# A change to a kernel

A Trainium2 kernel in Tile for eight cores. Each change is traced through the code before it is run; then its result is given, and at the end why.

## The reference

~~~python
import jax, jax.numpy as jnp
from jax import lax
import numpy as np
D_MODEL = 2048
BATCH = 1
SEQ = 256
DEPTH = 1
D_MIX = D_MODEL
D_FOX = D_MIX // 2
D_HGRN = D_MIX - D_FOX
FOX_HEADS = 8
FOX_HEAD_DIM = D_FOX // FOX_HEADS
HGRN_EXPAND = 128
HGRN_HEADS = D_HGRN // HGRN_EXPAND
HGRN_DV = D_HGRN // HGRN_HEADS
D_FF = 5632
CONV_WIDTH = 3
PLE_DIM = 256
Q_BLOCK = 128
CHUNK = 64
EPS = 1e-6
OFF_FOX_K = D_FOX
OFF_FOX_V = 2 * D_FOX
OFF_FOX_F = 3 * D_FOX
OFF_HG_Q = OFF_FOX_F + FOX_HEADS
OFF_HG_F = OFF_HG_Q + D_HGRN
OFF_HG_I = OFF_HG_F + D_HGRN
OFF_HG_G = OFF_HG_I + D_HGRN
N_IN = OFF_HG_G + D_HGRN
kernel_name = 'fox_hgrn2_parallel_hybrid_block'
def rms_norm(x, g):
    xf = x.astype(jnp.float32)
    y = xf * lax.rsqrt(jnp.mean(xf * xf, axis=-1, keepdims=True) + EPS)
    return (y * g.astype(jnp.float32)).astype(x.dtype)
def forgetting_attention(q, k, v, f_logit):
    b, s, h, dh = q.shape
    scale = dh ** -0.5
    c = jnp.cumsum(jax.nn.log_sigmoid(f_logit.astype(jnp.float32)), axis=1).transpose(0, 2, 1)
    qh = q.transpose(0, 2, 1, 3)
    kh = k.transpose(0, 2, 1, 3)
    vh = v.transpose(0, 2, 1, 3)
    outs = []
    for blk in range(s // Q_BLOCK):
        q0 = blk * Q_BLOCK
        q1 = q0 + Q_BLOCK
        logits = jnp.einsum('bhqd,bhkd->bhqk', qh[:, :, q0:q1], kh[:, :, :q1]).astype(jnp.float32) * scale
        logits = logits + c[:, :, q0:q1, None] - c[:, :, None, :q1]
        causal = (q0 + jnp.arange(Q_BLOCK))[:, None] >= jnp.arange(q1)[None, :]
        probs = jax.nn.softmax(jnp.where(causal, logits, -jnp.inf), axis=-1)
        outs.append(jnp.einsum('bhqk,bhkd->bhqd', probs.astype(v.dtype), vh[:, :, :q1]))
    o = jnp.concatenate(outs, axis=2)
    return o.transpose(0, 2, 1, 3).reshape(b, s, h * dh)
def hgrn2_recurrence(q, k, v, log_f):
    b, s, h, dk = q.shape
    dv = v.shape[-1]
    n = s // CHUNK
    def to_chunks(t):
        return t.astype(jnp.float32).reshape(b, n, CHUNK, h, t.shape[-1]).transpose(1, 0, 3, 2, 4)
    tri = jnp.arange(CHUNK)[:, None] >= jnp.arange(CHUNK)[None, :]
    def step(state, xs):
        qc, kc, vc, gc = xs
        cum = jnp.cumsum(gc, axis=2)
        o_inter = jnp.einsum('bhtk,bhkv->bhtv', qc * jnp.exp(cum), state)
        rel = jnp.where(tri[:, :, None], cum[:, :, :, None, :] - cum[:, :, None, :, :], -jnp.inf)
        scores = jnp.einsum('bhtk,bhsk,bhtsk->bhts', qc, kc, jnp.exp(rel))
        o_intra = jnp.einsum('bhts,bhsv->bhtv', scores, vc)
        last = cum[:, :, -1:, :]
        new_state = jnp.exp(last[:, :, 0, :])[..., None] * state + jnp.einsum('bhsk,bhsv->bhkv', kc * jnp.exp(last - cum), vc)
        return new_state, o_inter + o_intra
    state0 = jnp.zeros((b, h, dk, dv), jnp.float32)
    _, o = lax.scan(step, state0, (to_chunks(q), to_chunks(k), to_chunks(v), to_chunks(log_f)))
    return o.transpose(1, 0, 3, 2, 4).reshape(b, s, h, dv).astype(q.dtype)
def hgrn_lower_bounds(w_lb):
    cum = jnp.cumsum(jax.nn.softmax(w_lb.astype(jnp.float32), axis=0), axis=0)
    return cum - cum[0:1]
def token_mixer(h, w_in, b_f, lb, g_o, w_out):
    b, s, _ = h.shape
    z = h @ w_in
    fox_shape = (b, s, FOX_HEADS, FOX_HEAD_DIM)
    q_a = z[..., :OFF_FOX_K].reshape(fox_shape)
    k_a = z[..., OFF_FOX_K:OFF_FOX_V].reshape(fox_shape)
    v_a = z[..., OFF_FOX_V:OFF_FOX_F].reshape(fox_shape)
    f_a = z[..., OFF_FOX_F:OFF_HG_Q] + b_f
    y_fox = forgetting_attention(q_a, k_a, v_a, f_a)
    hg_shape = (b, s, HGRN_HEADS, HGRN_EXPAND)
    hv_shape = (b, s, HGRN_HEADS, HGRN_DV)
    q_b = z[..., OFF_HG_Q:OFF_HG_F]
    f_b = z[..., OFF_HG_F:OFF_HG_I].astype(jnp.float32)
    i_b = z[..., OFF_HG_I:OFF_HG_G]
    g_b = z[..., OFF_HG_G:]
    log_f = jnp.logaddexp(jnp.log(lb), jnp.log1p(-lb) + jax.nn.log_sigmoid(f_b))
    k_b = (1.0 - lb) * jax.nn.sigmoid(-f_b)
    o_b = hgrn2_recurrence(q_b.reshape(hg_shape), k_b.reshape(hg_shape), i_b.reshape(hv_shape), log_f.reshape(hg_shape))
    o_b = rms_norm(o_b, g_o) * jax.nn.silu(g_b.reshape(hv_shape))
    y = jnp.concatenate([y_fox, o_b.reshape(b, s, D_HGRN)], axis=-1)
    return y @ w_out
def conv_ffn(h, w_up, conv_w, conv_b, w_down):
    s = h.shape[1]
    u = h @ w_up
    u_pad = jnp.pad(u, ((0, 0), (CONV_WIDTH - 1, 0), (0, 0)))
    u = sum(conv_w[j] * u_pad[:, j:j + s] for j in range(CONV_WIDTH)) + conv_b
    gate, up = jnp.split(u, 2, axis=-1)
    return (jax.nn.silu(gate) * up) @ w_down
def setup_float32(seed: int = 0) -> dict:
    key = jax.random.key(0)
    ks = jax.random.split(key, 20)
    f32 = jnp.float32
    def nrm(k, shape, fan_in):
        return jax.random.normal(k, shape, f32) * fan_in ** -0.5
    def gain(k, shape):
        return 1.0 + 0.01 * jax.random.normal(k, shape, f32)
    return {
        'x': jax.random.normal(ks[0], (BATCH, SEQ, D_MODEL), f32),
        'p': jax.random.normal(ks[1], (DEPTH, BATCH, SEQ, PLE_DIM), f32),
        'g_mix_pre': gain(ks[2], (DEPTH, D_MODEL)),
        'w_in': nrm(ks[3], (DEPTH, D_MODEL, N_IN), D_MODEL),
        'b_fox_f': jax.random.uniform(ks[4], (DEPTH, FOX_HEADS), f32, minval=1.0, maxval=4.0),
        'w_hgrn_lb': 0.1 * jax.random.normal(ks[5], (DEPTH, D_HGRN), f32),
        'g_hgrn_out': gain(ks[6], (DEPTH, HGRN_DV)),
        'w_out': nrm(ks[7], (DEPTH, D_MIX, D_MODEL), D_MIX),
        'g_mix_post': gain(ks[8], (DEPTH, D_MODEL)),
        'g_ffn_pre': gain(ks[9], (DEPTH, D_MODEL)),
        'w_up': nrm(ks[10], (DEPTH, D_MODEL, 2 * D_FF), D_MODEL),
        'conv_w': nrm(ks[11], (DEPTH, CONV_WIDTH, 2 * D_FF), CONV_WIDTH),
        'conv_b': 0.01 * jax.random.normal(ks[12], (DEPTH, 2 * D_FF), f32),
        'w_down': nrm(ks[13], (DEPTH, D_FF, D_MODEL), D_FF),
        'g_ffn_post': gain(ks[14], (DEPTH, D_MODEL)),
        'g_ple_in': gain(ks[15], (DEPTH, D_MODEL)),
        'w_ple_gate': nrm(ks[16], (DEPTH, D_MODEL, D_MODEL), D_MODEL),
        'w_ple_proj': nrm(ks[17], (DEPTH, PLE_DIM, D_MODEL), PLE_DIM),
        'g_ple_post': gain(ks[18], (DEPTH, D_MODEL)),
    }
def reference_float32(x, p, g_mix_pre, w_in, b_fox_f, w_hgrn_lb, g_hgrn_out, w_out, g_mix_post,
              g_ffn_pre, w_up, conv_w, conv_b, w_down, g_ffn_post,
              g_ple_in, w_ple_gate, w_ple_proj, g_ple_post):
    lbs = hgrn_lower_bounds(w_hgrn_lb)
    h = x
    for i in range(DEPTH):
        mix = token_mixer(rms_norm(h, g_mix_pre[i]), w_in[i], b_fox_f[i], lbs[i], g_hgrn_out[i], w_out[i])
        h = h + rms_norm(mix, g_mix_post[i])
        ff = conv_ffn(rms_norm(h, g_ffn_pre[i]), w_up[i], conv_w[i], conv_b[i], w_down[i])
        h = h + rms_norm(ff, g_ffn_post[i])
        e = p[i] @ w_ple_proj[i]
        gate = jax.nn.sigmoid(rms_norm(h, g_ple_in[i]) @ w_ple_gate[i])
        h = h + rms_norm(e * gate, g_ple_post[i])
    return h
_drawn_inputs = setup_float32
def setup_float32(seed=0):
    import zlib
    import numpy as np
    out = dict(_drawn_inputs(seed))
    spreads = {}
    factors = {'g_mix_pre': 3.495,
     'g_hgrn_out': 34.377,
     'g_mix_post': 35.768,
     'g_ffn_pre': 40.4,
     'conv_b': 41.867,
     'g_ffn_post': 184.293,
     'g_ple_in': 175.018,
     'g_ple_post': 200.0}
    for name, (base, spread) in spreads.items():
        noise = np.random.default_rng([zlib.crc32(name.encode()), seed]).standard_normal(out[name].shape)
        drawn = base * np.exp(spread * noise) if base else spread * noise
        out[name] = __import__('jax').numpy.asarray(drawn.astype(out[name].dtype))
    for name, factor in factors.items():
        out[name] = (out[name] * factor).astype(out[name].dtype)
    return out
def setup_inputs():
    return {k: jnp.asarray(v).astype(jnp.bfloat16) for k, v in setup_float32(0).items()}
def reference(**inputs):
    out = reference_float32(**{k: v.astype(jnp.float32) for k, v in inputs.items()})
    return jax.tree.map(lambda v: v.astype(jnp.bfloat16), out)
~~~

## The kernel

This version passes the check below. Parts that the changes do not touch are left out, as marked.

~~~python
import numpy as np
import concourse.bass as bass
from concourse import mybir
from concourse.libnrt import PhysicalAddress, get_dma_mask_from_physical, logical_to_physical_core_id
ACTF = mybir.ActivationFunctionType
ALU = mybir.AluOpType
AX = mybir.AxisListType
BF = mybir.dt.bfloat16
HF = mybir.dt.float16
F32 = mybir.dt.float32
EPS = 1e-6
D = 2048
G8 = [list(range(8))]
HS = (64, 32, 16, 8, 4, 2, 1)
def input_shard_spec():
    a = ("core_a", "core_b", "hbm")
    c = ("hbm", "core_a", "core_b")
    return {
        "x": (None, None, "hbm"),
        "w_in": (None, "hbm", None),
        "g_mix_pre": (None, "hbm"),
        "w_out": (None, None, c),
        "w_down": (None, a, None),
        "w_ple_gate": (None, None, c),
        "w_ple_proj": (None, None, c),
        "g_mix_post": (None, c),
        "g_ffn_pre": (None, c),
        "g_ffn_post": (None, c),
        "g_ple_in": (None, c),
        "g_ple_post": (None, c),
    }
def _constants():
    t = np.arange(128)
    s = t[:, None]
    cols = [s > t]
    for h in HS:
        mid = t - t % (2 * h) + h - 1
        lower = (t % (2 * h)) < h
        cols.append(np.where(lower, (s > t) & (s <= mid), (s > mid) & (s <= t)))
    cols.append(s <= t)
    s32, t32 = np.arange(128)[:, None] % 32, np.arange(32)[None, :]
    for h in HS[2:]:
        same = (s32 // (2 * h)) == (t32 // (2 * h))
        cols.append(same & (s32 % (2 * h) < h) & (t32 % (2 * h) >= h))
    cols.append(s32 == t32)
    cols.append(np.where(s < t, -1e30, 0.0))
    return np.concatenate(cols, axis=1).astype(mybir.dt.np(BF))
def kernel(tc, ins, outs):
    nc = tc.nc
    pid = nc.sync.partition_id()
    E = mybir.EngineType
    with (
        tc.sbuf_pool(name="sb", bufs=1) as sb,
        tc.sbuf_pool(name="wk", bufs=2) as wk,
        tc.psum_pool(name="ps", bufs=1) as pp,
        tc.manual_schedule(engines={E.PE, E.Activation, E.DVE, E.Pool, E.SP}),
    ):
        _body(tc, nc, ins, outs, pid, sb, wk, pp)
def _body(tc, nc, ins, outs, pid, sb, wk, pp):
    act, vec, pool, pe, sp = nc.scalar, nc.vector, nc.gpsimd, nc.tensor, nc.sync
    share = {"fs00": "Yh0", "fs01": "Yf0", "fs10": "Yh1", "fs11": "Yf1", "fr00": "w_k", "fr01": "w_hg",
             "fr10": "w_v", "fr11": "x", "HP00": "w_hf", "HP01": "w_if", "HP10": "w_hq", "HP11": "w_q", "OT0": "EK", "OT1": "EQ", "HG": "EB",  "w_mx": "hT",
             "w_g": "w_o", "aT0": "prod", "uc0": "cst", "cb0": "snd0", "cb1": "snd1", "cb2": "snd2",
             "mg_m0": "r_hf", "mg_m1": "r_hq", "h_m0": "gg", "h_m1": "ge", "mg_f0": "r_k", "mg_f1": "r_hg",
             "h_f0": "r_v", "h_f1": "r_if", "t_z0": "gs", "t_z1": "ro", "u_z0": "r_q", "u_z1": "rB", "z0": "zt", "z1": "ab",
             "t_q": "t_hq", "t_k": "t_hq", "t_hg": "t_hq"}
    def S(name, shape, dt=BF):
        return sb.tile(shape, dt, name=name, tag=share.get(name, name))
    def W(name, shape, dt=BF):
        return wk.tile(shape, dt, name=name)
    def P(bank, name, shape, dt=F32):
        return pp.tile(shape, dt, name=name, tag=f"b{bank}")
    def mm(out, lhsT, rhs, start, stop):
        return pe.matmul(out, lhsT, rhs, start=start, stop=stop, skip_group_check=True)
    def after(inst, other):
        tc.add_manual_dep(inst.ins, other.ins.name,
                          mybir.DependencyInfo(mybir.DependencyClass.Sync, mybir.DependencyReason.DATA),
                          reason="placed by hand")
    slot_of = [(j % 4) * 2 + j // 4 for j in range(8)]
    epst = S("epst", [128, 1], F32)
    vec.memset(epst[:], EPS)
    def rsqrt(out, ssum, n):
        act.activation(out, ssum, ACTF.Ln, scale=1.0 / n, bias=epst[:])
        act.activation(out, out, ACTF.Exp, scale=-0.5)
    pair = pid // 2
    x = S("x", [128, 2, 1024])
    xsrc = ins["x"][0].rearrange("(a p) f -> p a f", p=128)
    for a in range(2):
        act.dma_start(out=x[:, a, :], in_=xsrc[:, a, :])
    act.preload_act_table_set("natural_log_exp_and_others")
    gv = S("gv", [13, 128])
    sp.dma_start(out=gv[0:8, :], in_=ins["g_mix_pre"][0].rearrange("(k f) -> k f", f=128))
    const = nc.inline_tensor(_constants(), name="mix_consts")
    cst = S("cst", list(const.shape))
# ... lines 95 to 97 left out
    c_cau = cst[:, 1344:1472]
    win = ins["w_in"][0].rearrange("(kt p) n -> p kt n", p=128)
    def load_in(name, off, gate=None, n=256):
        t = S(name, [128, 8, n])
        d = sp.dma_start(out=t[:, :, 0:256], in_=win[:, :, bass.ds(pair * 256 + off, 256)])
        if gate is not None:
            after(d, gate)
        return t
    w_hf = load_in("w_hf", 4104)
    w_hq = load_in("w_hq", 3080)
    mine = {e: e.partition_id() % 2 for e in (act, vec)}
    other = {e: (e.partition_id() + 1) % 2 for e in (act, vec)}
    ident = S("ident", [128, 128])
    pool.memset(ident[:], 1.0)
    pool.affine_select(ident[:], ident[:], pattern=[[1, 128]], base=0, channel_multiplier=-1,
                       compare_op=ALU.is_equal, fill=0.0)
    identf = S("identf", [128, 128], F32)
    pool.tensor_copy(identf[:], ident[:])
    identh = S("identh", [128, 128], HF)
    pool.tensor_copy(identh[:], ident[:])
    onec = S("onec", [128, 256])
# ... lines 119 to 122 left out
    def warm(bank, n):
        pw = P(bank, "pwarm", [128, 256])
        for _ in range(n):
            mm(pw[:], c_one, onec[:], True, True)
    AT = S("AT", [128, 2, 128], HF)
    pool.memset(AT[:], 0.0)
    Yh = [S(f"Yh{b}", [128, 8, 128], HF) for b in range(2)]
    Yf = [S(f"Yf{b}", [128, 8, 128], HF) for b in range(2)]
    STm = [S(f"STm{b}", [128, 8, 3], F32) for b in range(2)]
    H = [S(f"H{b}", [128, 8, 256], HF) for b in range(2)]
    fs = [[S(f"fs{b}{p}", [128, 8, 128]) for p in range(2)] for b in range(2)]
    def gather(cc, sem, dst, src):
        send(cc, sem, dst, src)()
    def send(cc, sem, dst, src):
        inc = cc.remote_dma_broadcast_einops(dst, src, remote_sem=sem, repeat="R p f -> S p R f")
        return lambda: cc.wait_inc(sem, inc, acquire=[dst])
    names = ("ss", "hf", "hq", "if", "q", "k", "hg", "v")
    width = {"ss": 2, "if": 258}
    recv = {n: S("r_" + n, [128, width.get(n, 256)], F32) for n in names}
    flat = [t[:] for t in Yh + Yf] + [STm[0][:], STm[1][:], H[0][:], H[1][:]] + [recv[n][:] for n in names]
    with tc.collective(replica_groups=G8, shared_outs=flat, sems=len(flat)) as cc:
        def sendbuf(n):
            w = width.get(n, 256)
            return sb.tile([128, w], F32, name="s_" + n, tag=f"snd{names.index(n) % 3}")
        def swap(n, src):
            sem = cc.sems[8 + names.index(n)]
            for arm in tc.SwitchCoreId([mybir.EngineType.Pool], n=128):
                dst = logical_to_physical_core_id(arm.logical ^ 1, arm.node_id_4, trn_type="TRN2")
                pa = PhysicalAddress.from_phys(dst)
                cc.remote_dma(recv[n][:], src[:], remote_sem=sem, pid=pa.pnc, routing_id=pa.rid,
                              dma_engine_mask=get_dma_mask_from_physical(arm.pa.phys, dst))
            cc.wait_inc(sem, 16, acquire=[recv[n][:]])
        ss = S("ss", [128, 2, 2], F32)
        s0 = S("s0", [128, 2], F32)
        rx = S("rx", [128, 2], F32)
        warm(5, 9)
        pg = P(6, "pg", [128, 8], BF)
        pe.transpose(pg[:], gv[0:8, :], ident[0:8, 0:8])
        gT = S("gT", [128, 8], F32)
        hT_ = S("hT", [128, 8, 256], HF)
        hT = [hT_[:, k, :] for k in range(8)]
        ptx = [P(g, f"ptx{g}", [128, 4, 128], BF) for g in range(4)]
        def evac(g):
            a, k0 = g // 2, 4 * (g % 2)
            o = hT_[:, k0 : k0 + 4, 128 * a : 128 * a + 128]
            if g != 1:
                vec.tensor_tensor(o, ptx[g][:], gT[:, k0 : k0 + 4].unsqueeze(2).to_broadcast([128, 4, 128]), ALU.mult)
            else:
                for k in range(4):
                    act.activation(o[:, k, :], ptx[g][:, k, :], ACTF.Copy, scale=gT[:, k0 + k : k0 + k + 1])
        for a in range(2):
            for kt in range(8):
                pe.transpose(ptx[2 * a + kt // 4][:, kt % 4, :], x[:, a, 128 * kt : 128 * kt + 128], ident[:])
        def square(a):
            ja = S(f"ja{a}", [128, 512])
            jv = S(f"jv{a}", [128, 512])
            act.activation(ja[:], x[:, a, 0:512], ACTF.Square, accum_out=ss[:, a, 0:1])
            return vec.scalar_tensor_tensor(jv[:], x[:, a, 512:1024], 1.0, x[:, a, 512:1024], ALU.mult, ALU.mult,
                                            accum_out=ss[:, a, 1:2])
        sq = square(0)
        vec.tensor_copy(gT[:], pg[:])
# ... lines 184 to 192 left out
        def tokmajor(bank, name, w, hook=None):
            ps = P(bank, name, [128, 2, 256])
            for b in range(2):
                if b and hook:
                    hook()
                for kt in range(8):
                    m = mm(ps[:, b, :], hT[kt][:, 128 * b : 128 * b + 128], w[:, kt, 0:256], b == 0 and kt == 0, kt == 7)
            return ps, m
        def featmajor(bank, name, w):
            ps = P(bank, name, [128, 2, 256])
            for h in range(2):
                for kt in range(8):
                    m = mm(ps[:, h, :], w[:, kt, 128 * h : 128 * h + 128], hT[kt], h == 0 and kt == 0, kt == 7)
            return ps, m
        def tok(ps, e, which, b=None):
            c = bass.ds(which[e] * 128, 128)
            return ps[:, :, c] if b is None else ps[:, b, c]
        def send_feat(n, ps):
            o = sendbuf(n)
            act.copy(o[:].unsqueeze(1), ps[:, bass.ds(other[act], 1), :])
            swap(n, o)
        def sum_feat(n, ps):
            t = S(f"t_{n}", [128, 256], F32)
            vec.tensor_tensor(t[:].unsqueeze(1), ps[:, bass.ds(mine[vec], 1), :], recv[n][:].unsqueeze(1), ALU.add)
            return t
# ... lines 218 to 268 left out
        zf = S("zf", [128, 2, 1], F32)
        vec.tensor_copy(s_if[:, 256:258].unsqueeze(2), pf[:, :, bass.ds(other[vec], 1)])
        vec.tensor_copy(zf[:], pf[:, :, bass.ds(mine[vec], 1)])
        act.activation(kk[:], zm[:], ACTF.Exp)
        qT = S("qT", [128, 2, 128], HF)
# ... lines 274 to 279 left out
        EB = S("EB", [128, 2, 8, 128], HF)
        for b in range(2):
            for c in range(2):
                pD = P(2 * b + c, f"pD{b}{c}", [128, 512])
                if b == 1 and c == 0:
                    mm(pD[:, 0:128], lf[:, b, :], c_pre, True, True)
                    mm(pD[:, 128:512], lf[:, b, :], c_seg[:, 128:512], True, True)
                else:
                    mm(pD[:], lf[:, b, :], c_seg[:, 512 * c : 512 * c + 512], True, True)
                act.activation(EB[:, b, 4 * c : 4 * c + 4, :].rearrange("p l t -> p (l t)"), pD[:], ACTF.Exp)
# ... lines 290 to 297 left out
        EK = S("EK", [128, 2, 8, 128], HF)
        EQ = S("EQ", [128, 2, 8, 128], HF)
        def products(e, b, c, which=(0, 1)):
            for dst, src, skip in [((EK, kT, 1), (EQ, qT, 0))[i] for i in which]:
                l0 = 1 if c == 0 and b == skip else 4 * c
                l1 = 4 * c + 4
                e.tensor_tensor(dst[:, b, l0:l1, :], EB[:, b, l0:l1, :],
                                src[:, b, :].unsqueeze(1).to_broadcast([128, l1 - l0, 128]), ALU.mult)
        ps_hg, m_hg = featmajor(4, "ps_hg", w_hg)
        send_feat("hg", ps_hg)
        products(vec, 0, 0)
        products(vec, 0, 1)
        fa = S("fa", [128, 2], F32)
        lff = S("lff", [128, 2], HF)
        zf_ = zf[:, :, 0]
        bfx = S("bfx", [128, 1], F32)
        vec.tensor_copy(bfx[:], bfox[:])
        vec.tensor_tensor(zf_, zf_, recv["if"][:, 256:258], ALU.add)
        for b in range(2):
            vec.tensor_scalar(zf[:, b, :], zf[:, b, :], rx[:, b : b + 1], bfx[:], ALU.mult, ALU.add)
        act.activation(fa[:], zf_, ACTF.Abs)
        act.activation(fa[:], fa[:], ACTF.Exp, scale=-1.0)
        act.activation(fa[:], fa[:], ACTF.Ln, bias=1.0)
        products(vec, 1, 0)
        products(vec, 1, 1)
        ps_k, m_k = featmajor(7, "ps_k", w_k)
        w_o = S("w_o", [128, 16, 256])
        osrc = ins["w_out"][0].rearrange("(kt p) n -> p kt n", p=128)
        def load_o(gate, q):
            d = sp.dma_start(out=w_o[:, 8 * q : 8 * q + 8, :], in_=osrc[:, 8 * q : 8 * q + 8, :])
            after(d, gate)
        load_o(m_hg, 0)
        load_o(m_k, 1)
        send_feat("k", ps_k)
        t_q = sum_feat("q", ps_q)
        fq = S("fq", [128, 256], HF)
        vec.scalar_tensor_tensor(fq[:], t_q[:], float(128 ** -0.5), rB[:], ALU.mult, ALU.mult)
        vec.tensor_scalar(zf_, zf_, 0.0, -1.0, ALU.min, ALU.mult)
        vec.tensor_tensor(lff[:], zf_, fa[:], ALU.add)
        iv = S("iv", [128, 2, 128], HF)
        r_i = recv["if"][:, 0:256].rearrange("p (b c) -> p b c", b=2)
        for b in range(2):
            vec.scalar_tensor_tensor(iv[:, b], tok(pz_if, vec, mine, b), rx[:, b : b + 1], r_i[:, b], ALU.mult, ALU.add)
# ... lines 341 to 346 left out
        for b in range(2):
            for g in range(4):
                sl = slice(32 * g, 32 * g + 32)
                mm(pAd[sl, b, 5, :], kT[:, b, sl], qT[:, b, sl], True, True)
                for l in range(5):
                    mm(pAd[sl, b, l, :], EK[:, b, 3 + l, sl], EQ[:, b, 3 + l, sl], True, True)
        pA = P(0, "pA", [128, 3, 128])
        for b in range(2):
# ... lines 355 to 360 left out
        vec.tensor_tensor(prod[:], pAd[:].rearrange("p b l t -> p b (l t)"),
                          c_msk.unsqueeze(1).to_broadcast([128, 2, 192]), ALU.mult)
        t_k = sum_feat("k", ps_k)
        vec.tensor_tensor(fk[:], t_k[:], rB[:], ALU.mult)
# ... lines 365 to 387 left out
        def hook():
            mm(pS[:, 0:128], fq[:, 0:128], fk[:, 0:128], False, True)
            mm(pS[:, 128:384], fq[:, 128:256], fk[:], False, True)
# ... lines 391 to 409 left out
        pO_ = pO[:].rearrange("p b t -> p (b t)")
        act.activation(osq[:], pO_, ACTF.Square)
        pR = P(1, "pR", [128, 256])
        mm(pR[:], c_one, osq[:], True, True)
# ... lines 414 to 428 left out
        PT = S("PT", [128, 3, 128], HF)
# ... lines 430 to 438 left out
        mm(pY[:, 1, :], vv[:, 1, :], PT[:, 2, :], False, True)
        yhg = S("yhg", [128, 256], HF)
        yfx = S("yfx", [128, 256], HF)
        y_hg = vec.tensor_tensor(yhg[:], gs[:], ro[:], ALU.mult)
        y_done = act.copy(yfx[:], pY[:].rearrange("p b t -> p (b t)"))
        for b in range(2):
            gather(cc, cc.sems[b], Yh[b][:], yhg[:, 128 * b : 128 * b + 128])
            gather(cc, cc.sems[2 + b], Yf[b][:], yfx[:, 128 * b : 128 * b + 128])
        warm(3, 14)
        def load(gate, out, in_):
            d = sp.dma_start(out=out, in_=in_)
            after(d, gate)
        w_u = S("w_u", [128, 16, 2, 704])
        usrc = ins["w_up"][0].rearrange("(kt p) n -> p kt n", p=128)
        def load_u(gate, c0, c1, q0, q1, n):
            for q in range(q0, q1):
                k, half = n * (q // 2), q % 2
                load(gate, w_u[:, k : k + n, half, c0:c1], usrc[:, k : k + n, bass.ds(pid * 704 + 5632 * half + c0, c1 - c0)])
        xo = S("xo", [128, 2, 256])
        gp = {n: S(n, [128, 256]) for n in ("g_mix_post", "g_ffn_post", "g_ple_post")}
        load(m_hg, xo[:], xsrc[:, :, bass.ds(pair * 256, 256)])
        load(m_hg, gp["g_mix_post"][:], ins["g_mix_post"][0:1, :].to_broadcast([128, 256]))
        cwr = S("cwr", [8, 704])
        pt = S("pt", [128, 2, 256])
        w_pr = S("w_pr", [128, 2, 256])
        for half in range(2):
            cols = bass.ds(pid * 704 + 5632 * half, 704)
            load(m_k, cwr[3 * half : 3 * half + 3, :], ins["conv_w"][0][:, cols])
            load(m_k, cwr[6 + half : 7 + half, :], ins["conv_b"][0:1, cols])
        load(m_k, pt[:], ins["p"][0, 0].rearrange("(a p) f -> p a f", p=128))
        load(m_k, w_pr[:], ins["w_ple_proj"][0].rearrange("(k p) n -> p k n", p=128))
        load_u(m_v, 0, 256, 0, 3, 4)
        load_u(y_done, 0, 256, 3, 5, 4)
        def stats(b, name, src, gpost, res):
            st = S(f"st_{name}{b}", [128, 3], F32)
            mg = S(f"mg_{name}{b}", [128, 256], F32)
            j1, j2, j3 = (W(f"j{i}", [128, 256]) for i in range(3))
            vec.tensor_tensor(mg[:], src, gpost, ALU.mult)
            act.activation(j1[:], src, ACTF.Square, accum_out=st[:, 0:1])
            vec.scalar_tensor_tensor(j2[:], mg[:], 2.0, res, ALU.mult, ALU.mult, accum_out=st[:, 1:2])
            m = act.activation(j3[:], mg[:], ACTF.Square, accum_out=st[:, 2:3])
            return st, mg, m
        def post_rstd(b, name, ST):
            rd = S(f"rd_{name}{b}", [128, 3], F32)
            r = S(f"r_{name}{b}", [128, 2], F32)
            vec.tensor_reduce(rd[:], ST[:].rearrange("p r f -> p f r"), AX.X, ALU.add)
            rsqrt(r[:, 0:1], rd[:, 0:1], D)
            return rd, r
        def pre_rstd(b, name, rd, r, ssq):
            q = S(f"q_{name}{b}", [128, 1], F32)
            vec.scalar_tensor_tensor(q[:], rd[:, 2:3], r[:, 0:1], rd[:, 1:2], ALU.mult, ALU.add)
            vec.scalar_tensor_tensor(q[:], q[:], r[:, 0:1], ssq, ALU.mult, ALU.add)
            rsqrt(r[:, 1:2], q[:], D)
            return q
        def residual(b, name, mg, r, res, dt=F32):
            h = S(f"h_{name}{b}", [128, 256], dt)
            vec.scalar_tensor_tensor(h[:], mg[:], r[:, 0:1], res, ALU.mult, ALU.add)
            return h
        def featurize(b, name, t, gpre, bank, dt, idn):
            pT = P(bank, f"pT_{name}{b}", [128, 2, 128], dt)
            o = S(f"o_{name}{b}", [128, 2, 128], dt)
            for m in range(2):
                pe.transpose(pT[:, m, :], t[:, 128 * m : 128 * m + 128], idn[:])
            d = vec.tensor_tensor(o[:], pT[:], gpre.unsqueeze(2).to_broadcast([128, 2, 128]), ALU.mult)
            return o, d, pT
        def project(b):
            pM = P(5 + b, f"pM{b}", [128, 256])
            for half, Y in ((1, Yh[b]), (0, Yf[b])):
                for k in range(8):
                    mm(pM[:], Y[:, k, :], w_o[:, 8 * half + k, :],
                       half == 1 and k == 0, half == 0 and k == 7)
            return pM
        def mix_norm(b, pT):
            o = S(f"o_m{b}", [128, 2, 128], HF)
            d = vec.tensor_tensor(o[:], pT[:], gT2[:, 0:2].unsqueeze(2).to_broadcast([128, 2, 128]), ALU.mult)
            return o, d
        def turn(b, bank, hn):
            pT = P(bank, f"pT_m{b}", [128, 2, 128], HF)
            for m in range(2):
                pe.transpose(pT[:, m, :], hn[:, 128 * m : 128 * m + 128], identh[:])
            return pT
        w_mx = S("w_mx", [128, 16, 128])
        ubank = ((0, 1, 2), (3, 4, 7))
        NS = (4, 4, 3)
        pU = [None, None]
        def up_banks(b):
            pU[b] = [P(ubank[b][i], f"pU{b}{i}", [128, 4, 128]) for i in range(3)]
        def up_mm(b, slot, kt):
            w = w_mx[:, kt, :] if slot == 10 else w_u[:, kt, slot % 2, 128 * (slot // 2) : 128 * (slot // 2) + 128]
            mm(pU[b][slot // 4][:, slot % 4, :], w, H[b][:, slot_of[kt // 2], 128 * (kt % 2) : 128 * (kt % 2) + 128],
               kt == 0 and slot % 4 == 0, kt == 15)
        def up(b, slots, k0, k1):
            for kt in range(k0, k1):
                for slot in slots:
                    up_mm(b, slot, kt)
        sq1 = S("sq1", [128, 1], F32)
        og = S("og", [128, 2, 128], HF)
        h1, q1 = [None] * 2, [None] * 2
        hn = [S(f"hn{b}", [128, 256], HF) for b in range(2)]
        pM0 = project(0)
        st0 = S("st_m0", [128, 3], F32)
        mg0 = S("mg_m0", [128, 256], F32)
        vec.tensor_tensor(mg0[:], pM0[:], gp["g_mix_post"][:], ALU.mult)
        j1, j2, j3 = (W(f"j{i}", [128, 256]) for i in range(3))
        act.activation(j1[:], pM0[:], ACTF.Square, accum_out=st0[:, 0:1])
        m0 = vec.scalar_tensor_tensor(j2[:], mg0[:], 2.0, xo[:, 0, :], ALU.mult, ALU.mult, accum_out=st0[:, 1:2])
        act.activation(j3[:], mg0[:], ACTF.Square, accum_out=st0[:, 2:3])
        gather(cc, cc.sems[4], STm[0][:], st0[:])
        load_u(m0, 0, 256, 5, 8, 4)
        pM1 = project(1)
        st1 = S("st_m1", [128, 3], F32)
        mg1 = S("mg_m1", [128, 256], F32)
        j1, j2, j3 = (W(f"j{i}", [128, 256]) for i in range(3))
        rd0, r0 = post_rstd(0, "m", STm[0])
        vec.tensor_tensor(mg1[:], pM1[:], gp["g_mix_post"][:], ALU.mult)
        act.activation(j1[:], pM1[:], ACTF.Square, accum_out=st1[:, 0:1])
        q1[0] = pre_rstd(0, "m", rd0, r0, s0[:, 0:1])
        h1[0] = residual(0, "m", mg0, r0, xo[:, 0, :])
        vec.scalar_tensor_tensor(j2[:], mg1[:], 2.0, xo[:, 1, :], ALU.mult, ALU.mult, accum_out=st1[:, 1:2])
        act.activation(j3[:], mg1[:], ACTF.Square, accum_out=st1[:, 2:3])
        vec.tensor_scalar(hn[0][:], h1[0][:], r0[:, 1:2], None, ALU.mult)
        wait_st1 = send(cc, cc.sems[5], STm[1][:], st1[:])
        pcw = P(3, "pcw", [128, 6, 8], BF)
        for j in range(5):
# ... lines 563 to 571 left out
        o, d0 = mix_norm(0, pTm0)
        wait_h0 = send(cc, cc.sems[6], H[0][:], o[:].rearrange("p m t -> p (m t)"))
        wait_st1()
        wait_h0()
# ... lines 576 to 588 left out
        h1[1] = residual(1, "m", mg1, r1, xo[:, 1, :])
        vec.tensor_scalar(hn[1][:], h1[1][:], r1[:, 1:2], None, ALU.mult)
        pTm1 = turn(1, 6, hn[1])
        o, d1 = mix_norm(1, pTm1)
        wait_h1 = send(cc, cc.sems[7], H[1][:], o[:].rearrange("p m t -> p (m t)"))
        wait_h1()
        load_u(d1, 256, 704, 4, 16, 2)
# ... lines 596 to 619 left out
        w_g = S("w_g", [128, 16, 256])
# ... lines 621 to 627 left out
    HP = [[S(f"HP{b}{m}", [128, 8, 128]) for m in range(2)] for b in range(2)]
    STz = [S(f"STz{b}", [128, 8, 1], F32) for b in range(2)]
    OT = [S(f"OT{b}", [128, 8, 256]) for b in range(2)]
    HG = S("HG", [128, 8, 256], HF)
    flat = [t[:] for u in (fr[0], fr[1], STf, HP[0], HP[1], STz, OT, [HG]) for t in u]
    with tc.collective(replica_groups=G8, shared_outs=flat, sems=17) as cc:
# ... lines 634 to 638 left out
        def conv_head(b, i, then=None):
            n = NS[i]
            lo = 4 * i
            uc = S(f"uc{len(cbs) % 2}", [128, 4, 128], HF)
            cb = S(f"cb{i}", [128, 4, 128], HF)
            c1 = S("c1", [128, 4, 128], HF)
            c0 = S("c0", [128, 4, 128], HF)
            cbs[b, i] = cb
            act.copy(uc[:, 0:n, :], pU[b][i][:, 0:n, :])
            if then:
                then()
            if b == 0:
                sl = slice(lo, lo + n)
                pool.tensor_copy(hal[:, sl, :], uc[:, 0:n, 126:128])
                pool.tensor_tensor(hc[:, sl, 0], hal[:, sl, 1], cw[:, sl, 1], ALU.mult)
                pool.tensor_tensor(hm[:, sl], hal[:, sl, 0], cw[:, sl, 0], ALU.mult)
                pool.tensor_tensor(hc[:, sl, 0], hc[:, sl, 0], hm[:, sl], ALU.add)
                pool.tensor_tensor(hc[:, sl, 1], hal[:, sl, 1], cw[:, sl, 0], ALU.mult)
            for s in range(n):
                w = cw[:, lo + s, :]
                if s % 2:
                    act.activation(cb[:, s, :], uc[:, s, :], ACTF.Identity, scale=w[:, 2:3], bias=w[:, 3:4])
                else:
                    vec.tensor_scalar(cb[:, s, :], uc[:, s, :], w[:, 2:3], w[:, 3:4], ALU.mult, ALU.add)
                if s % 2:
                    act.activation(c0[:, s, :], uc[:, s, :], ACTF.Copy, scale=w[:, 0:1])
                else:
                    vec.tensor_scalar(c0[:, s, :], uc[:, s, :], w[:, 0:1], None, ALU.mult)
            vec.tensor_tensor(c1[:, 0:n, :], uc[:, 0:n, :], cwh[:, lo : lo + n, :].to_broadcast([128, n, 128]), ALU.mult)
            vec.tensor_tensor(cb[:, 0:n, 1:128], cb[:, 0:n, 1:128], c1[:, 0:n, 0:127], ALU.add)
            vec.tensor_tensor(cb[:, 0:n, 2:128], cb[:, 0:n, 2:128], c0[:, 0:n, 0:126], ALU.add)
            if b == 1:
                vec.tensor_tensor(cb[:, 0:n, 0:2], cb[:, 0:n, 0:2], hc[:, lo : lo + n, :], ALU.add)
        def conv_tail(b, i):
            cb = cbs[b, i]
            sg = W("sg", [128, 2, 128], HF)
            act.activation(sg[:], cb[:, 0 : 3 : 2, :], ACTF.Silu)
            if i == 2:
                um = W("um", [64, 128], HF)
                vec.tensor_copy(um[:], cb[64:128, 2, :])
                vec.tensor_tensor(aT[b][:, 4, :], sg[:, 0, :], cb[:, 1, :], ALU.mult)
                vec.tensor_tensor(aT[b][0:64, 5, :], sg[0:64, 1, :], um[:], ALU.mult)
                vec.tensor_copy(aT[b][64:128, 5, :], aT[b][0:64, 5, :])
            else:
                vec.tensor_tensor(aT[b][:, 2 * i : 2 * i + 2, :], sg[:], cb[:, 1:4:2, :], ALU.mult)
        act.preload_act_table_set("silu_and_others")
# ... lines 685 to 704 left out
        def w_dc(c):
            return w_d[:].rearrange("p j (r q f) -> p j q r f", r=8, q=4)[:, :, c]
        def down(b, c):
            if c % 2 == 0:
                for e in (0, 1):
                    pds[b, c + e] = P(dbank[b][c + e], f"pd{b}{c + e}", [128, 8, 64])
                    sl = slice(64 * e, 64 * e + 64)
                    mm(pds[b, c + e][:].rearrange("p r f -> p (r f)"), aT[b][sl, 5, :], w_dc(c + e)[sl, 5], True, False)
            pd = pds[b, c]
            for j in range(5):
                mm(pd[:].rearrange("p r f -> p (r f)"), aT[b][:, j, :], w_dc(c)[:, j], False, j == 4)
            return pd
        def evacuate(b, c, pd, e):
            c2 = 64 * (c % 2)
            (act.copy if e is act else vec.tensor_copy)(
                fs[b][c // 2][:, :, c2 : c2 + 64].rearrange("p (k h) f -> p h k f", h=2),
                pd[:].rearrange("p (h k) f -> p h k f", h=2))
            if c % 2:
                p = c // 2
                sem = cc.sems[2 * b + p]
                inc = cc.remote_dma_broadcast_einops(fr[b][p][:], fs[b][p][:], remote_sem=sem,
                                                     rearrange="R P S F -> S P R F")
                cc.wait_inc(sem, inc, acquire=[fr[b][p][:]])
        mgf = [S(f"mg_f{b}", [128, 256], F32) for b in range(2)]
        stf = [S(f"st_f{b}", [128, 6], F32) for b in range(2)]
        of = [S(f"o_f{b}", [128, 2, 128]) for b in range(2)]
        def piece(b, m, bank):
            pF = P(bank, f"pF{b}{m}", [128, 128])
            for r in range(8):
                mm(pF[:], ident[:], fr[b][m][:, r, :], r == 0, r == 7)
            return pF
        def piece_stats(b, m, pF):
            cols = slice(128 * m, 128 * m + 128)
            j1, j2, j3 = (W(f"j{i}", [128, 256]) for i in range(3))
            mg, st = mgf[b][:, cols], stf[b]
            vec.tensor_tensor(mg, pF[:], gp["g_ffn_post"][:, cols], ALU.mult)
            act.activation(j1[:, 0:128], pF[:], ACTF.Square, accum_out=st[:, 3 * m : 3 * m + 1])
            vec.scalar_tensor_tensor(j2[:, 0:128], mg, 2.0, h1[b][:, cols], ALU.mult, ALU.mult,
                                     accum_out=st[:, 3 * m + 1 : 3 * m + 2])
            act.activation(j3[:, 0:128], mg, ACTF.Square, accum_out=st[:, 3 * m + 2 : 3 * m + 3])
        def stats_send(b):
            gather(cc, cc.sems[4 + b], STf[b][:], stf[b][:])
        def first_rstd(b):
            rd = S(f"rd_f{b}", [128, 3], F32)
            r = S(f"r_f{b}", [128, 2], F32)
            vec.tensor_reduce(rd[:], STf[b][:].rearrange("p r (q f) -> p f (r q)", f=3), AX.X, ALU.add)
            rsqrt(r[:, 0:1], rd[:, 0:1], D)
            return rd, r
        def piece_turn(b, m, t, bank, dt, idn):
            pT = P(bank, f"pT_f{b}{m}", [128, 128], dt)
            pe.transpose(pT[:], t[:, 128 * m : 128 * m + 128], idn[:])
            return pT
        def piece_send(b, m, pT):
            vec.tensor_scalar(of[b][:, m, :], pT[:], gT2[:, 2 + m : 3 + m], None, ALU.mult)
            gather(cc, cc.sems[((6, 16), (7, 13))[b][m]], HP[b][m][:], of[b][:, m, :])
        def piece_mm(pG, b, m, k0=0, k1=8):
            for k in range(k0, k1):
                mm(pG[:], HP[b][m][:, slot_of[k], :], w_g[:, 2 * k + m, :], m == 0 and k == 0, m == 1 and k == 7)
        def ple_mm(pG, X, k0=0, k1=16):
            for kt in range(k0, k1):
                mm(pG[:], X[:, slot_of[kt // 2], 128 * (kt % 2) : 128 * (kt % 2) + 128], w_g[:, kt, :], kt == 0, kt == 15)
        def gated(b, t):
            z = S(f"z{b}", [128, 256], F32)
            jz = W("j0", [128, 256])
            st = S(f"st_z{b}", [128, 1], F32)
            vec.tensor_tensor(z[:], t[:], eh[:, b, :], ALU.mult)
            vec.scalar_tensor_tensor(jz[:], z[:], 1.0, z[:], ALU.mult, ALU.mult, accum_out=st[:])
            gather(cc, cc.sems[8 + b], STz[b][:], st[:])
            return z
        def gain(z):
            vec.tensor_tensor(z[:], z[:], gp["g_ple_post"][:], ALU.mult)
        def final_rstd(b):
            rd = S(f"rd_z{b}", [128, 1], F32)
            r = S(f"r_z{b}", [128, 1], F32)
            vec.tensor_reduce(rd[:], STz[b][:].rearrange("p r f -> p f r"), AX.X, ALU.add)
            rsqrt(r[:], rd[:], D)
            return r
        def finish(b, z, r, h2):
            ot = S(f"ot{b}", [128, 256])
            vec.scalar_tensor_tensor(ot[:], z[:], r, h2[:], ALU.mult, ALU.add)
            n = 64 if b else 128
            for t in range(128 // n):
                sl = slice(n * t, n * t + n)
                gather(cc, cc.sems[10 + 4 * t * b + b], OT[b][sl], ot[sl])
                for h in range(2):
                    (act if b and h else sp).dma_start(out=outs[0][0][128 * b + n * t : 128 * b + n * t + n, 1024 * h : 1024 * h + 1024].rearrange("t (k f) -> t k f", k=4),
                                 in_=OT[b][sl, h : 8 : 2, :])
        gather(cc, cc.sems[12], HG[:], og[:].rearrange("p m t -> p (m t)"))
        conv_head(1, 1)
        conv_tail(1, 1)
        pdA = [down(0, c) for c in range(4)]
        conv_head(1, 2)
        evacuate(0, 0, pdA[0], act)
        conv_tail(1, 2)
        evacuate(0, 1, pdA[1], act)
        evacuate(0, 2, pdA[2], vec)
# ... lines 801 to 805 left out
        for m in range(2):
            piece_stats(0, m, pF[m])
        stats_send(0)
        pdB += [down(1, 1)]
        evacuate(1, 1, pdB[1], act)
        pdB += [down(1, 2)]
        rdA, rA = first_rstd(0)
        hbA = residual(0, "fb", mgf[0], rA, h1[0][:], BF)
        pT = [piece_turn(0, m, hbA, (2, 5)[m], BF, ident) for m in range(2)]
        for m in range(2):
            piece_send(0, m, pT[m])
        pre_rstd(0, "f", rdA, rA, q1[0][:])
        h2A = residual(0, "f", mgf[0], rA, h1[0][:])
        evacuate(1, 2, pdB[2], vec)
        pdB += [down(1, 3)]
        evacuate(1, 3, pdB[3], act)
        act.preload_act_table_set("sigmoid_and_others")
        pGA = P(7, "pG0", [128, 256])
        pF1a = piece(1, 0, 3)
        piece_stats(1, 0, pF1a)
        piece_mm(pGA, 0, 0, 0, 4)
        pTa = piece_turn(1, 0, mgf[1], 4, F32, identf)
        piece_send(1, 0, pTa)
        piece_mm(pGA, 0, 0, 4, 8)
        piece_mm(pGA, 0, 1)
        pF1b = piece(1, 1, 0)
        piece_stats(1, 1, pF1b)
        pTb = piece_turn(1, 1, mgf[1], 2, F32, identf)
        stats_send(1)
        piece_send(1, 1, pTb)
        tA = S("t_z0", [128, 256], F32)
        act.activation(tA[:], pGA[:], ACTF.Sigmoid, scale=rA[:, 1:2])
        act.preload_act_table_set("natural_log_exp_and_others")
        zA = gated(0, tA)
        pGh = P(5, "pGh", [128, 256])
        ple_mm(pGh, HG)
        pGB = P(6, "pG1", [128, 256])
        piece_mm(pGB, 1, 0)
        piece_mm(pGB, 1, 1)
        rdB, rB_ = first_rstd(1)
        qr = S("qr", [128, 2], F32)
        rr = S("rr", [128, 2], F32)
        vec.tensor_reduce(qr[:, 1:2], STz[0][:].rearrange("p r f -> p f r"), AX.X, ALU.add)
# ... lines 849 to 855 left out
        finish(0, zA, rr[:, 1:2], h2A)
        h2B = residual(1, "f", mgf[1], rB_, h1[1][:])
        tB = S("t_z1", [128, 256], F32)
        vec.scalar_tensor_tensor(tB[:], pGB[:], rB_[:, 0:1], Gh[:], ALU.mult, ALU.add)
# ... lines 860 to 865 left out
~~~

## The check

Each version is built for the chip and then run in the instruction-level simulator with its race detector on. The run must end, and the outputs must be finite and agree with the reference within bounds. A version can fail by a data race, a semaphore race, a deadlock, NaN or inf, wrong values, a read of memory that it has not written, or a refusal by the build. The simulator fills memory that was never written with NaN and refuses most reads of bytes that still belong to an earlier tile. Tile gives a tile its slot at its first write; tiles of one tag take their slots in the order in which the code first writes them, while other ready work may be reordered; a deadlock over slots is found when the kernel is built. The race detector takes semaphore waits and drains, with what follows from them, as order. Queue order serves between TensorE's matmuls and transposes, except in the row-tile case below; on another engine it does not order a compute instruction's write after an earlier compute instruction's read, whatever the distance. It also counts as data races, when nothing orders them, two engines on one PSUM bank and 32-partition quadrant, reads included; two matmuls from different row tiles of one tiling mode into one bank and quadrant; and two Pool instructions in which different Q7 cores both read or both write the same 16 partitions, the cores being counted from each operand's start partition. A wait on an engine's compute instruction covers its earlier compute instructions. Most reads of SBUF or PSUM bytes last written under another tensor's name are refused, padding included.

## Change 1, to the kernel above

~~~diff
--- before.py
+++ after.py
@@ -14,20 +14,19 @@
 HS = (64, 32, 16, 8, 4, 2, 1)
 def input_shard_spec():
     a = ("core_a", "core_b", "hbm")
-    c = ("hbm", "core_a", "core_b")
     return {
         "x": (None, None, "hbm"),
         "w_in": (None, "hbm", None),
         "g_mix_pre": (None, "hbm"),
-        "w_out": (None, None, c),
+        "w_out": (None, None, a),
         "w_down": (None, a, None),
-        "w_ple_gate": (None, None, c),
-        "w_ple_proj": (None, None, c),
-        "g_mix_post": (None, c),
-        "g_ffn_pre": (None, c),
-        "g_ffn_post": (None, c),
-        "g_ple_in": (None, c),
-        "g_ple_post": (None, c),
+        "w_ple_gate": (None, None, a),
+        "w_ple_proj": (None, None, a),
+        "g_mix_post": (None, a),
+        "g_ffn_pre": (None, a),
+        "g_ffn_post": (None, a),
+        "g_ple_in": (None, a),
+        "g_ple_post": (None, a),
     }
 def _constants():
     t = np.arange(128)
@@ -76,7 +75,6 @@
         tc.add_manual_dep(inst.ins, other.ins.name,
                           mybir.DependencyInfo(mybir.DependencyClass.Sync, mybir.DependencyReason.DATA),
                           reason="placed by hand")
-    slot_of = [(j % 4) * 2 + j // 4 for j in range(8)]
     epst = S("epst", [128, 1], F32)
     vec.memset(epst[:], EPS)
     def rsqrt(out, ssum, n):
@@ -106,6 +104,7 @@
     w_hf = load_in("w_hf", 4104)
     w_hq = load_in("w_hq", 3080)
     mine = {e: e.partition_id() % 2 for e in (act, vec)}
+    from_partner = (vec.partition_id() % 2 + vec.partition_id() // 4) % 2
     other = {e: (e.partition_id() + 1) % 2 for e in (act, vec)}
     ident = S("ident", [128, 128])
     pool.memset(ident[:], 1.0)
@@ -137,9 +136,10 @@
         inc = cc.remote_dma_broadcast_einops(dst, src, remote_sem=sem, repeat="R p f -> S p R f")
         return lambda: cc.wait_inc(sem, inc, acquire=[dst])
     names = ("ss", "hf", "hq", "if", "q", "k", "hg", "v")
+    xc = S("xc", [128, 2, 2, 256])
     width = {"ss": 2, "if": 258}
     recv = {n: S("r_" + n, [128, width.get(n, 256)], F32) for n in names}
-    flat = [t[:] for t in Yh + Yf] + [STm[0][:], STm[1][:], H[0][:], H[1][:]] + [recv[n][:] for n in names]
+    flat = [t[:] for t in Yh + Yf] + [STm[0][:], STm[1][:], H[0][:], H[1][:]] + [recv[n][:] for n in names] + [xc[:, 1]]
     with tc.collective(replica_groups=G8, shared_outs=flat, sems=len(flat)) as cc:
         def sendbuf(n):
             w = width.get(n, 256)
@@ -152,6 +152,16 @@
                 cc.remote_dma(recv[n][:], src[:], remote_sem=sem, pid=pa.pnc, routing_id=pa.rid,
                               dma_engine_mask=get_dma_mask_from_physical(arm.pa.phys, dst))
             cc.wait_inc(sem, 16, acquire=[recv[n][:]])
+        def swap_x(sem):
+            for arm in tc.SwitchCoreId([mybir.EngineType.Pool], n=128):
+                rank = arm.logical % 8
+                dst = logical_to_physical_core_id(arm.logical ^ 1, arm.node_id_4, trn_type="TRN2")
+                pa = PhysicalAddress.from_phys(dst)
+                c = 256 * ((rank ^ 1) % 4)
+                for h in range(2):
+                    cc.remote_dma(xc[:, 1, h], x[:, h, c : c + 256], remote_sem=sem, pid=pa.pnc, routing_id=pa.rid,
+                                  dma_engine_mask=get_dma_mask_from_physical(arm.pa.phys, dst))
+            cc.wait_inc(sem, 32, acquire=[xc[:, 1]])
         ss = S("ss", [128, 2, 2], F32)
         s0 = S("s0", [128, 2], F32)
         rx = S("rx", [128, 2], F32)
@@ -305,6 +315,7 @@
                                 src[:, b, :].unsqueeze(1).to_broadcast([128, l1 - l0, 128]), ALU.mult)
         ps_hg, m_hg = featmajor(4, "ps_hg", w_hg)
         send_feat("hg", ps_hg)
+        swap_x(cc.sems[16])
         products(vec, 0, 0)
         products(vec, 0, 1)
         fa = S("fa", [128, 2], F32)
@@ -323,6 +334,8 @@
         ps_k, m_k = featmajor(7, "ps_k", w_k)
         w_o = S("w_o", [128, 16, 256])
         osrc = ins["w_out"][0].rearrange("(kt p) n -> p kt n", p=128)
+        d = sp.dma_start(out=xc[:, 0], in_=xsrc[:, :, bass.ds((pid % 4) * 256, 256)])
+        after(d, m_hg)
         def load_o(gate, q):
             d = sp.dma_start(out=w_o[:, 8 * q : 8 * q + 8, :], in_=osrc[:, 8 * q : 8 * q + 8, :])
             after(d, gate)
@@ -445,6 +458,8 @@
             gather(cc, cc.sems[b], Yh[b][:], yhg[:, 128 * b : 128 * b + 128])
             gather(cc, cc.sems[2 + b], Yf[b][:], yfx[:, 128 * b : 128 * b + 128])
         warm(3, 14)
+        xo = S("xo", [128, 2, 256])
+        vec.tensor_copy(xo[:].unsqueeze(1), xc[:, bass.ds(from_partner, 1)])
         def load(gate, out, in_):
             d = sp.dma_start(out=out, in_=in_)
             after(d, gate)
@@ -454,9 +469,7 @@
             for q in range(q0, q1):
                 k, half = n * (q // 2), q % 2
                 load(gate, w_u[:, k : k + n, half, c0:c1], usrc[:, k : k + n, bass.ds(pid * 704 + 5632 * half + c0, c1 - c0)])
-        xo = S("xo", [128, 2, 256])
         gp = {n: S(n, [128, 256]) for n in ("g_mix_post", "g_ffn_post", "g_ple_post")}
-        load(m_hg, xo[:], xsrc[:, :, bass.ds(pair * 256, 256)])
         load(m_hg, gp["g_mix_post"][:], ins["g_mix_post"][0:1, :].to_broadcast([128, 256]))
         cwr = S("cwr", [8, 704])
         pt = S("pt", [128, 2, 256])
@@ -525,7 +538,7 @@
             pU[b] = [P(ubank[b][i], f"pU{b}{i}", [128, 4, 128]) for i in range(3)]
         def up_mm(b, slot, kt):
             w = w_mx[:, kt, :] if slot == 10 else w_u[:, kt, slot % 2, 128 * (slot // 2) : 128 * (slot // 2) + 128]
-            mm(pU[b][slot // 4][:, slot % 4, :], w, H[b][:, slot_of[kt // 2], 128 * (kt % 2) : 128 * (kt % 2) + 128],
+            mm(pU[b][slot // 4][:, slot % 4, :], w, H[b][:, kt // 2, 128 * (kt % 2) : 128 * (kt % 2) + 128],
                kt == 0 and slot % 4 == 0, kt == 15)
         def up(b, slots, k0, k1):
             for kt in range(k0, k1):
@@ -759,10 +772,10 @@
             gather(cc, cc.sems[((6, 16), (7, 13))[b][m]], HP[b][m][:], of[b][:, m, :])
         def piece_mm(pG, b, m, k0=0, k1=8):
             for k in range(k0, k1):
-                mm(pG[:], HP[b][m][:, slot_of[k], :], w_g[:, 2 * k + m, :], m == 0 and k == 0, m == 1 and k == 7)
+                mm(pG[:], HP[b][m][:, k, :], w_g[:, 2 * k + m, :], m == 0 and k == 0, m == 1 and k == 7)
         def ple_mm(pG, X, k0=0, k1=16):
             for kt in range(k0, k1):
-                mm(pG[:], X[:, slot_of[kt // 2], 128 * (kt % 2) : 128 * (kt % 2) + 128], w_g[:, kt, :], kt == 0, kt == 15)
+                mm(pG[:], X[:, kt // 2, 128 * (kt % 2) : 128 * (kt % 2) + 128], w_g[:, kt, :], kt == 0, kt == 15)
         def gated(b, t):
             z = S(f"z{b}", [128, 256], F32)
             jz = W("j0", [128, 256])
@@ -786,9 +799,8 @@
             for t in range(128 // n):
                 sl = slice(n * t, n * t + n)
                 gather(cc, cc.sems[10 + 4 * t * b + b], OT[b][sl], ot[sl])
-                for h in range(2):
-                    (act if b and h else sp).dma_start(out=outs[0][0][128 * b + n * t : 128 * b + n * t + n, 1024 * h : 1024 * h + 1024].rearrange("t (k f) -> t k f", k=4),
-                                 in_=OT[b][sl, h : 8 : 2, :])
+                sp.dma_start(out=outs[0][0][128 * b + n * t : 128 * b + n * t + n, :],
+                             in_=OT[b][sl].rearrange("p k f -> p (k f)"))
         gather(cc, cc.sems[12], HG[:], og[:].rearrange("p m t -> p (m t)"))
         conv_head(1, 1)
         conv_tail(1, 1)
@@ -827,15 +839,21 @@
         pTa = piece_turn(1, 0, mgf[1], 4, F32, identf)
         piece_send(1, 0, pTa)
         piece_mm(pGA, 0, 0, 4, 8)
-        piece_mm(pGA, 0, 1)
+        piece_mm(pGA, 0, 1, 0, 3)
         pF1b = piece(1, 1, 0)
-        piece_stats(1, 1, pF1b)
-        pTb = piece_turn(1, 1, mgf[1], 2, F32, identf)
-        stats_send(1)
-        piece_send(1, 1, pTb)
+        piece_mm(pGA, 0, 1, 3, 8)
+        mg, j4 = mgf[1][:, 128:256], W("j2", [128, 256])
+        vec.tensor_tensor(mg, pF1b[:], gp["g_ffn_post"][:, 128:256], ALU.mult)
+        j1 = W("j1", [128, 256])
+        act.activation(j1[:, 0:128], pF1b[:], ACTF.Square, accum_out=stf[1][:, 3:4])
         tA = S("t_z0", [128, 256], F32)
         act.activation(tA[:], pGA[:], ACTF.Sigmoid, scale=rA[:, 1:2])
         act.preload_act_table_set("natural_log_exp_and_others")
+        pTb = piece_turn(1, 1, mgf[1], 2, F32, identf)
+        for i, (c, f) in enumerate(((h1[1][:, 128:256], 2.0), (mg, 1.0))):
+            vec.scalar_tensor_tensor(j4[:, 0:128], mg, f, c, ALU.mult, ALU.mult, accum_out=stf[1][:, 4 + i : 5 + i])
+        stats_send(1)
+        piece_send(1, 1, pTb)
         zA = gated(0, tA)
         pGh = P(5, "pGh", [128, 256])
         ple_mm(pGh, HG)
~~~

### Trace

1. The diff, hunk by hunk.
 - Spec: `w_out`, `w_ple_gate`, `w_ple_proj` and five gains move from `("hbm","core_a","core_b")` to `("core_a","core_b","hbm")`.
 - `slot_of` is removed; its uses in `up_mm`, `piece_mm` and `ple_mm` become `kt // 2` or `k`.
 - `from_partner` is added as a register value on the Vector engine.
 - `xc` is new, [128,2,2,256] BF; `xc[:, 1]` joins `flat`, and `sems=len(flat)` grows.
 - `swap_x` is new: two remote DMAs per arm, a wait for 32, called with `cc.sems[16]` after `send_feat("hg", ps_hg)`.
 - An SP load fills `xc[:, 0]` at `(pid % 4) * 256`.
 - `xo` is now a Vector copy from `xc` instead of a load.
 - `finish` writes the output with one DMA instead of two halves.
 - The tail: `piece_stats(1, 1, ...)` is expanded and reordered around the Sigmoid; `piece_mm(pGA, 0, 1)` is split 0..3 and 3..8.

2. Placement before the change. Old `slot_of = (j % 4) * 2 + j // 4` gives 0,2,4,6,1,3,5,7. Column block j was therefore held by core 2*(j%4) + j//4, so core pid held block 4*(pid%2) + pid//2. This agrees with the old load `pair * 256` inside the half of `x` chosen by hbm = pid%2. After the change the hbm index is the least significant, so core pid holds block pid, and block k comes from core k.

3. Does `xo` now hold block pid? Global columns 256*pid lie in half pid//4 at offset 256*(pid%4). Core pid has half pid%2.
 - Core 0: half 0 wanted, half 0 held, `from_partner` = 0, reads `xc[:, 0]` at 0. Right.
 - Core 1: half 0 wanted, half 1 held, (1+0)%2 = 1. Its partner, rank 0, sends c = 256*((0^1)%4) = 256 from half 0. Right.
 - Core 4: half 1 wanted, half 0 held, (0+1)%2 = 1. Rank 5 sends c = 256*(4%4) = 0 from half 1. Right.
 - Core 7: (1+1)%2 = 0, own half 1 at 768. Right.

 The shapes are [128,1,2,256] on both sides of the copy, and BF in both.

4. Semaphore of the new swap. `flat` held 4 (Yh, Yf) + 2 (STm) + 2 (H) + 8 (recv) = 16; with `xc[:, 1]` it is 17, so index 16 exists. `swap` used 8 to 15, the gathers 0 to 7. The two DMAs give 16 each, and `cc.wait_inc(sem, 32, ...)` waits for the full sum, never for 16. The Trainium skill's DMA page warns that an intermediate value on a shared semaphore proves nothing; only the total is used here, so this closes.

5. Could `swap_x` hang? Every core issues its sends on Pool before its wait, at the same place in the program, and the partner relation rank^1 is mutual. The source `x` was loaded and transposed much earlier. No wait of the partner stands between its previous `swap` and its send except the same one. No cycle appears.

6. Who writes `xc` before `vec.tensor_copy(xo..., xc[:, bass.ds(from_partner, 1)])`? Part 0 is written by the SP DMA gated on `m_hg`; part 1 by the partner, acquired by the Pool wait. Both stand earlier in the code under the name `xc`, and the two parts are disjoint bytes. `xo` has its first write there and its readers, `xo[:, 0, :]` and `xo[:, 1, :]`, come later. `x` shares its slot with `fr11`, belonging to the second collective, whose entry comes after the swap. The growth is 2 KiB per partition; the total cannot be formed, since lines are left out.

7. Consumers of the mixer side. `project` sums `Y[:, k, :]` against `w_o[:, 8 * half + k, :]`: rows by head, which is core k = 2*pair + pid%2, untouched by the column split. `up_mm` reads `H[b][:, kt // 2, ...]`: slot k from core k is now features 256*k, matching `w_u` rows kt = 2k, 2k+1. First trip kt=0 slot 0, middle kt=9 slot 4, last kt=15 slot 7. Consistent. `piece_mm` and `ple_mm` agree in the same way with `w_g` rows 2k+m.

8. Output of `finish`. `OT[b][sl]` is [n,8,256] with slot k = block k; `"p k f -> p (k f)"` gives 2048 columns in global order. For n=128 and n=64 the DRAM rows match. Correct for the new placement.

9. The FFN down projection crosses blocks too, so its permutation needs a test. `w_dc` splits the 2048 columns as `(r q f)` with r=8, q=4: r is the block of 256 columns. `pd` is [128, 8, 64] with r in the middle. `evacuate` then writes
 `fs[b][c // 2][:, :, c2 : c2 + 64].rearrange("p (k h) f -> p h k f", h=2)` from `pd[:].rearrange("p (h k) f -> p h k f", h=2)`.
 Source r = 4h + k goes to slot 2k + h. By hand: r=0 to 0, r=1 to 2, r=3 to 6, r=4 to 1, r=6 to 5, r=7 to 7. That is `slot_of` spelled as a rearrange.

10. Does any hunk change it? The hunks near it touch `piece_mm`, `ple_mm`, `finish` and the tail; `evacuate` and its send `rearrange="R P S F -> S P R F"` stay as they were. The S axis selects the receiving core, so core 1 receives block 4, core 2 block 1, core 4 block 2. Only cores 0 and 7 receive their own block. The load of `w_d` is left out and is not changed by the diff; under the old placement this same chain delivered block 4*(pid%2) + pid//2, so it still delivers that block.

11. The consequence. On core 1 `piece` sums `fr[b][m]` over r to FFN columns of block 4. `piece_stats` multiplies them by `gp["g_ffn_post"]`, now block 1, and crosses them with `h1[b]`, block 1. `residual(0, "f", mgf[0], rA, h1[0][:])` adds block 4 of the FFN to block 1 of the stream. The sum of squares over cores for the first rstd stays right, but the added vector is in the wrong columns. The gain is about 184, so the FFN term is large beside the rest; six of eight blocks are wrong. The values remain finite.

12. The reordered tail. `stf[1]` column 3 comes from the Square of `pF1b`, column 4 from 2*mg*h1, column 5 from mg*mg: the same sums as `piece_stats`. `pF1b` is in bank 0, `pGA` in bank 7, so interleaving the two accumulations clears no bits of the other. `pTb` in bank 2 follows the write of `mg`. All six columns are written before `stats_send(1)`; the Pool order of sends is unchanged on every core. The vector operands are in SBUF, or one PSUM input. The two writes of `j4` are on one engine, and dependency tracking adds the needed waits. No fault here.

13. Weighing. The transfer of `x`, the semaphore counts, the slots and the output all close. The unchanged `evacuate` permutation contradicts the new placement on every run and on every schedule, and it raises no error of memory or order. The forecast is a run that ends with finite values far from the reference. The remaining doubt is an earlier build refusal, such as of space or of a sliced shared output, which nothing printed supports.

Verdict before the run: it gives wrong values (chance of passing: 4 in 100).

### Result

The version gave wrong values.

~~~text
AssertionError: relative error 1.054804e+00 > 2e-2
assert 1.0548042308120769 < 0.02
~~~

## Trying a fix

Steps 9 to 11 found this: `evacuate` still puts block 4h + k in slot 2k + h. The relative error 1.054804e+00 against the bound 2e-2 fits FFN columns in the wrong blocks on six of eight cores. A repair must put block r in slot r.

~~~diff
--- before.py
+++ after.py
@@ -731,6 +731,5 @@
             c2 = 64 * (c % 2)
             (act.copy if e is act else vec.tensor_copy)(
-                fs[b][c // 2][:, :, c2 : c2 + 64].rearrange("p (k h) f -> p h k f", h=2),
-                pd[:].rearrange("p (h k) f -> p h k f", h=2))
+                fs[b][c // 2][:, :, c2 : c2 + 64], pd[:])
             if c % 2:
                 p = c // 2
~~~

Both sides of the copy are [128, 8, 64], so slot r takes block r and the send gives core r the columns that its gain and residual use. Bytes, engines, waits and counts stay the same, and no space is added. The run already reached the comparison of values. The remaining risk is a second placement slip in a left-out line, such as the load of `w_d`, hidden by the first error. Chance of passing: 93 in 100.

The patched version passed the check.

The pass confirms that `evacuate` was the only fault that the check could see, and that no left-out line, the load of `w_d` included, keeps the old placement. It does not test any other hunk alone, and the patched version was not run on a chip. The plain copy cures the fault: it moves the data to other slots, adds no order and gives up no part of the change.

## Why change 1 failed

The rule that decides the case is that the slot axis S of the push `"R P S F -> S P R F"` picks the receiving core, so slot r must hold the block that core r owns. It comes from the arithmetic of the printed code; the message shows only the size of the error.

Before the change the old spec placed block r on core 2*(r%4) + r//4, which is the slot that the rearrange filled. A chip runs the same addressing, so the failing version would be wrong there too (not run).

The trace in hindsight. The forecast was right. Step 9's hand mapping and step 10's remark that `evacuate` stays as it was decided it.

Step 5 is false in giving "Every core issues its sends on Pool before its wait" as a reason: this `cc.wait_inc` executes nothing on Pool. It only declares that the semaphore will gain 32, and later accesses to `xc[:, 1]` on that core wait for that count. Step 6's "acquired by the Pool wait" is false likewise: the Vector copy waits for the 32 itself. Step 4's "waits for the full sum" and step 5's "except the same one" carry the same slip. The conclusions of all three survive.

Step 10 rested partly on the left-out load of `w_d`; the pass of the patched version bears it out. The failing version had already been built and run as far as the comparison of values, which settled step 13's doubt about space and the sliced shared output.

To carry over. When a sharding spec's axis order changes, list every place that encodes the old block-to-core order, including a rearrange inside an evacuation before a push, and map a few blocks by hand to the receiving core.
